# Gate/up projection: one full-bank matmul over the hi and lo activations, with weight staging and activation operands moved into the mixer pool

A Trainium2 kernel in Tile, reviewed for correctness before it was run.

## The reference

~~~python
import math
import jax, jax.numpy as jnp
from jax import lax
import numpy as np
D_MODEL = 2048
BATCH = 1
SEQ = 512
DEPTH = 1
HEAD_DIM = 128
MIX_WIDTH = D_MODEL
A_HEADS = MIX_WIDTH // (2 * HEAD_DIM)
B_HEADS = MIX_WIDTH // (2 * HEAD_DIM)
A_WIDTH = A_HEADS * HEAD_DIM
B_WIDTH = B_HEADS * HEAD_DIM
DIFF_DIM = HEAD_DIM // 2
IN_WIDTH = 3 * A_WIDTH + 3 * B_WIDTH
DILATED_CONFIGS = ((128, 1), (512, 4), (2048, 16))
ROPE_THETA = 500000.0
ROPE_FRACTION = 4
D_FF = ((-(-8 * D_MODEL // 3) + 255) // 256) * 256
Q_BLOCK = 128
RMS_EPS = 1e-6
SUBLN_EPS = 1e-5
NEG_INF = -1e30
kernel_name = 'hybrid_dilated_diff_attn_encoder_block'
def rmsnorm(x, g, eps=RMS_EPS):
    xf = x.astype(jnp.float32)
    y = xf * lax.rsqrt(jnp.mean(xf * xf, axis=-1, keepdims=True) + eps)
    return (y * g.astype(jnp.float32)).astype(x.dtype)
def rope_tables(seq, rot_dim):
    inv_freq = ROPE_THETA ** (-jnp.arange(0, rot_dim, 2, dtype=jnp.float32) / rot_dim)
    ang = jnp.arange(seq, dtype=jnp.float32)[:, None] * inv_freq[None, :]
    return jnp.cos(ang), jnp.sin(ang)
def rope(x, cos, sin):
    r2 = cos.shape[-1]
    shape = (x.shape[1],) + (1,) * (x.ndim - 3) + (r2,)
    c, s = cos.reshape(shape), sin.reshape(shape)
    x1, x2 = x[..., :r2], x[..., r2:2 * r2]
    return jnp.concatenate([x1 * c - x2 * s, x2 * c + x1 * s, x[..., 2 * r2:]], axis=-1).astype(x.dtype)
def dilated_branch(q, k, v, dil, half):
    B, S, H, Dh = q.shape
    L = S // dil
    nb = -(-L // half)
    Lp = nb * half
    def by_residue(a):
        return a.reshape(B, L, dil, H, Dh).transpose(0, 2, 3, 1, 4)
    qs = jnp.pad(by_residue(q), ((0, 0), (0, 0), (0, 0), (0, Lp - L), (0, 0))).reshape(B, dil, H, nb, half, Dh)
    kpad = ((0, 0), (0, 0), (0, 0), (half, Lp - L + half), (0, 0))
    kp = jnp.pad(by_residue(k), kpad).reshape(B, dil, H, nb + 2, half, Dh)
    vp = jnp.pad(by_residue(v), kpad).reshape(B, dil, H, nb + 2, half, Dh)
    def band(a):
        return jnp.concatenate([a[:, :, :, :-2], a[:, :, :, 1:-1], a[:, :, :, 2:]], axis=4)
    kb, vb = band(kp), band(vp)
    s = jnp.einsum('brhnqe,brhnke->brhnqk', qs, kb, preferred_element_type=jnp.float32) * (Dh ** -0.5)
    blk = jnp.arange(nb)[:, None, None]
    qa = jnp.arange(half)[None, :, None]
    kj = jnp.arange(3 * half)[None, None, :]
    kpos = blk * half - half + kj
    dist = kj - half - qa
    mask = (jnp.abs(dist) <= half) & (kpos >= 0) & (kpos < L)
    s = jnp.where(mask, s, NEG_INF)
    m = jnp.max(s, axis=-1, keepdims=True)
    p = jnp.exp(s - m)
    den = jnp.sum(p, axis=-1)
    o = jnp.einsum('brhnqk,brhnke->brhnqe', p, vb.astype(jnp.float32)) / den[..., None]
    lse = m[..., 0] + jnp.log(den)
    o = o.reshape(B, dil, H, Lp, Dh)[:, :, :, :L].transpose(0, 3, 1, 2, 4).reshape(B, S, H, Dh)
    lse = lse.reshape(B, dil, H, Lp)[:, :, :, :L].transpose(0, 3, 1, 2).reshape(B, S, H)
    return o, lse
def dilated_attention(q, k, v):
    outs, lses = [], []
    for window, dil in DILATED_CONFIGS:
        o, lse = dilated_branch(q, k, v, dil, window // (2 * dil))
        outs.append(o)
        lses.append(lse)
    w = jax.nn.softmax(jnp.stack(lses, axis=0), axis=0)
    return jnp.einsum('gbsh,gbshe->bshe', w, jnp.stack(outs, axis=0))
def diff_attention(q, k, v, lam):
    B, S, H, _, d = q.shape
    nqb = S // Q_BLOCK
    qb = q.reshape(B, nqb, Q_BLOCK, H, 2, d).transpose(1, 0, 3, 4, 2, 5)
    kt = k.transpose(0, 2, 3, 1, 4)
    vt = v.transpose(0, 2, 1, 3)
    def one_block(qblk):
        s = jnp.einsum('bhcqe,bhcke->bhcqk', qblk, kt, preferred_element_type=jnp.float32) * (d ** -0.5)
        p = jax.nn.softmax(s, axis=-1)
        a = p[:, :, 0] - lam * p[:, :, 1]
        return jnp.einsum('bhqk,bhke->bhqe', a, vt.astype(jnp.float32))
    o = lax.map(one_block, qb)
    return o.transpose(1, 0, 3, 2, 4).reshape(B, S, H, 2 * d)
def setup_inputs(seed: int = 0) -> dict:
    key = jax.random.key(seed)
    ks = jax.random.split(key, 11)
    f32 = jnp.float32
    def dense(k, shape):
        return jax.random.normal(k, shape, f32) * (shape[-2] ** -0.5)
    def gain(k, shape):
        return 1.0 + 0.02 * jax.random.normal(k, shape, f32)
    return {
        'x': jax.random.normal(ks[0], (BATCH, SEQ, D_MODEL), f32),
        'norm_attn': gain(ks[1], (DEPTH, D_MODEL)),
        'w_in': dense(ks[2], (DEPTH, D_MODEL, IN_WIDTH)),
        'lambda_qk': 0.1 * jax.random.normal(ks[3], (DEPTH, 4, DIFF_DIM), f32),
        'subln': gain(ks[4], (DEPTH, 2 * DIFF_DIM)),
        'w_out': dense(ks[5], (DEPTH, MIX_WIDTH, D_MODEL)),
        'norm_ffn': gain(ks[6], (DEPTH, D_MODEL)),
        'w_gate': dense(ks[7], (DEPTH, D_MODEL, D_FF)),
        'w_up': dense(ks[8], (DEPTH, D_MODEL, D_FF)),
        'w_down': dense(ks[9], (DEPTH, D_FF, D_MODEL)),
        'norm_final': gain(ks[10], (D_MODEL,)),
    }
def reference(x, norm_attn, w_in, lambda_qk, subln, w_out, norm_ffn, w_gate, w_up, w_down, norm_final):
    B, S, _ = x.shape
    cos_a, sin_a = rope_tables(S, HEAD_DIM // ROPE_FRACTION)
    cos_b, sin_b = rope_tables(S, DIFF_DIM // ROPE_FRACTION)
    splits = [A_WIDTH, 2 * A_WIDTH, 3 * A_WIDTH, 3 * A_WIDTH + B_WIDTH, 3 * A_WIDTH + 2 * B_WIDTH]
    for l in range(DEPTH):
        h = rmsnorm(x, norm_attn[l])
        proj = h @ w_in[l]
        qa, ka, va, qb, kb, vb = jnp.split(proj, splits, axis=-1)
        qa = rope(qa.reshape(B, S, A_HEADS, HEAD_DIM), cos_a, sin_a)
        ka = rope(ka.reshape(B, S, A_HEADS, HEAD_DIM), cos_a, sin_a)
        va = va.reshape(B, S, A_HEADS, HEAD_DIM)
        ya = dilated_attention(qa, ka, va).astype(x.dtype).reshape(B, S, A_WIDTH)
        lam_init = 0.8 - 0.6 * math.exp(-0.3 * l)
        lq = lambda_qk[l].astype(jnp.float32)
        lam = jnp.exp(jnp.sum(lq[0] * lq[1])) - jnp.exp(jnp.sum(lq[2] * lq[3])) + lam_init
        qb = rope(qb.reshape(B, S, B_HEADS, 2, DIFF_DIM), cos_b, sin_b)
        kb = rope(kb.reshape(B, S, B_HEADS, 2, DIFF_DIM), cos_b, sin_b)
        vb = vb.reshape(B, S, B_HEADS, 2 * DIFF_DIM)
        yb = diff_attention(qb, kb, vb, lam)
        yb = (rmsnorm(yb, subln[l], SUBLN_EPS) * (1.0 - lam_init)).astype(x.dtype).reshape(B, S, B_WIDTH)
        x = x + jnp.concatenate([ya, yb], axis=-1) @ w_out[l]
        h = rmsnorm(x, norm_ffn[l])
        x = x + (jax.nn.silu(h @ w_gate[l]) * (h @ w_up[l])) @ w_down[l]
    return rmsnorm(x, norm_final)
_drawn_inputs = setup_inputs
def setup_inputs(seed=0):
    import zlib
    import numpy as np
    out = dict(_drawn_inputs(seed))
    spreads = {}
    factors = {'norm_attn': 2.67,
     'lambda_qk': 8.0,
     'subln': 5.097,
     'norm_ffn': 4.218,
     'norm_final': 2.864}
    for name, (base, spread) in spreads.items():
        noise = np.random.default_rng([zlib.crc32(name.encode()), seed]).standard_normal(out[name].shape)
        drawn = base * np.exp(spread * noise) if base else spread * noise
        out[name] = __import__('jax').numpy.asarray(drawn.astype(out[name].dtype))
    for name, factor in factors.items():
        out[name] = (out[name] * factor).astype(out[name].dtype)
    return out
~~~

## The kernel before

This version passed the check below.

~~~python
import math
from contextlib import ExitStack
import numpy as np
import concourse.bass as bass
import concourse.tile as tile
from concourse import mybir
from concourse._compat import with_exitstack
F32 = mybir.dt.float32
F32R = mybir.dt.float32r
I32 = mybir.dt.int32
AF = mybir.ActivationFunctionType
OP = mybir.AluOpType
AX = mybir.AxisListType
P = 128
S = 512
D = 2048
KT = D // P
NT = S // P
H = 8
HD = 128
FF = 5632
NF = FF // P
CF = 4
NCH = NF // CF
HC = (NCH - 1) // 2
NP = KT // 2
LAST_OUT = 4 * 8 + 2 * H * 6 - 1
EPS = 1e-6
SUB_EPS = 1e-5
LAM_INIT = 0.8 - 0.6 * math.exp(0.0)
MAGIC = 0x5F3759DF
SWAP_A = [(i + 16) % 32 for i in range(32)]
SWAP_B = [(i + 8) % 16 for i in range(16)] + list(range(16, 32))
A_STEPS = "r0,p0,r1,p1,,,s0,,s1,,s2,t0,s3,t1,,t2,o0,t3,,,o1"
B_LAST = "r0,p0,r1,p1,p2,,,s0,,s1,,s2,t0,s3,t1,,t2,o0,t3,,o1,,n0,,,,n1"
WARM = 10
B_STEPS = "r0,p0,r1,p1,p2,,,s0,,s1,,s2,t0,s3,t1,,t2,o0,t3,,,o1,,,n0,,,,,,n1"
@with_exitstack
def encoder_block(ctx: ExitStack, tc: tile.TileContext, io):
    nc = tc.nc
    pe, act, dve, pool = nc.tensor, nc.scalar, nc.vector, nc.gpsimd
    ctx.enter_context(tc.manual_schedule(engines={mybir.EngineType.PE}))
    def enter(name, bufs, **kw):
        return ctx.enter_context(tc.tile_pool(name=name, bufs=bufs, **kw))
    const = enter("const", 1)
    tiny = enter("tiny", 6)
    wst = enter("wst", 3)
    wsh = enter("wsh", 3)
    wsl = enter("wsl", 3)
    psum = enter("psum", 8, space=bass.MemoryType.PSUM)
    work = enter("work", 4, side="right")
    def stage(name, bufs, side="left"):
        return tc.alloc_tile_pool(name=name, bufs=bufs, side=side, reuse_waits="tile")
    bigx = stage("bigx", KT)
    half = stage("half", 16, "right")
    early = stage("early", 1, "right")
    biga = stage("biga", KT, "right")
    pools = {}
    def bank():
        return psum.tile([P, 512], F32, name="bank")
    def a_tile(dt=F32R):
        return biga.tile([P, 1024], dt, name="at")
    def x_tile(dt=F32R):
        return bigx.tile([P, 1024], dt, name="xt")
    def w_tile():
        return work.tile([P, 512], F32, name="wk")
    def h_tile():
        return half.tile([P, 512], F32, name="hf")
    def y_tile():
        return pools["ys"].tile([P, 512], F32, name="y")
    def c_tile():
        return pools["acts"].tile([P, 1024], F32R, name="ac")
    def small(n):
        return tiny.tile([P, n], F32, name=f"sm{n}")
    order = []
    order += [io["w1"][0, 0, b] for b in range(4)]
    for h in range(2 * H):
        for b in range(2):
            order += [io["w1"][h // 2, 1 + h % 2, 2 * b + i] for i in range(2)]
            if h < 2 * H - 2:
                order.append(io["w1"][h // 2 + 1, 0, 2 * (h % 2) + b])
    for c in range(4):
        order += [io["w2"][c, b] for b in range(8)]
    for p in range(2):
        for g in range(4):
            order += [io["w4"][c, g, b] for c in range(p * HC, (p + 1) * HC) for b in range(2)]
    order += [io["w4"][NCH - 1, g, b] for g in range(4) for b in range(2)]
    ready = []
    state = {"next": 0}
    AHEAD = 1
    def fetch():
        i = len(ready)
        st = wst.tile([P, 1024], F32, name="st")
        if i >= len(order) - 8:
            hi, lo = c_tile(), c_tile()
        else:
            hi = wsh.tile([P, 1024], F32R, name="hi")
            lo = wsl.tile([P, 1024], F32R, name="lo")
        for s in (slice(0, 256), slice(256, 1024)) if i == 0 else (slice(0, 1024),):
            nc.sync.dma_start(st[:, s], order[i][:, s])
            act.copy(hi[:, s], st[:, s])
            dve.tensor_sub(lo[:, s], st[:, s], hi[:, s].bitcast(F32))
            if s.stop == 256:
                load_x(0)
        ready.append((hi, lo))
    def batch():
        i = state["next"]
        state["next"] += 1
        last = LAST_OUT if i <= LAST_OUT else len(order) - 1
        while len(ready) <= min(i + (AHEAD if i else 0), last):
            fetch()
        return ready[i]
    ident = const.tile([P, P], F32, name="ident")
    ga = const.tile([P, KT], F32, name="ga")
    gf = const.tile([P, KT], F32, name="gf")
    xh = []
    def load_x(j):
        if j:
            st = a_tile(F32)
            nc.sync.dma_start(st, io["xT"][j])
        else:
            st = first_x
            nc.sync.dma_start(st[:, 512:], io["xT"][0][:, 512:])
        for i in range(2):
            k = 2 * j + i
            src = st[:, i * 512:(i + 1) * 512]
            t = x_tile()
            act.activation(t[:, :512], src, AF.Copy, scale=ga[:, k:k + 1])
            dve.scalar_tensor_tensor(t[:, 512:], src, ga[:, k:k + 1], t[:, :512].bitcast(F32),
                                     op0=OP.mult, op1=OP.subtract)
            xh.append(t)
    def rsqrt(v, n):
        nh = small(n)
        dve.tensor_scalar_mul(nh, v, -0.5)
        y = small(n)
        dve.tensor_scalar(y.bitcast(I32), v.bitcast(I32), 1, None, op0=OP.logical_shift_right)
        dve.tensor_scalar(y.bitcast(I32), y.bitcast(I32), -1, MAGIC, op0=OP.mult, op1=OP.add)
        for _ in range(3):
            t = small(n)
            if n == 1:
                dve.scalar_tensor_tensor(t, y, nh, y, op0=OP.mult, op1=OP.mult)
            else:
                dve.tensor_mul(t, y, y)
                dve.tensor_mul(t, t, nh)
            y2 = small(n)
            dve.scalar_tensor_tensor(y2, t, 1.5, y, op0=OP.add, op1=OP.mult)
            y = y2
        return y
    def spread(cols, n=NT):
        b = bank()
        for t in range(n):
            pe.transpose(b[:, t * P:(t + 1) * P], cols[:, t:t + 1].to_broadcast([P, P]), ident)
        return b
    def mm3(out, lh, ll, rh, rl, start, stop, **kw):
        pe.matmul(out, lh, rh, start=start, stop=False, **kw)
        pe.matmul(out, lh, rl, start=False, stop=False, **kw)
        pe.matmul(out, ll, rh, start=False, stop=stop, **kw)
    rstd = const.tile([P, NT], F32, name="rstd")
    tabs = {}
    def tables():
        rb = spread(rstd)
        for n in ("ca", "sa", "cb", "sb"):
            rows = 32 if n == "sa" else P
            t = early.tile([P, 512], F32, name=n)
            nc.sync.dma_start(t[:rows], io[n])
            dve.tensor_mul(t[:rows], t[:rows], rb[:rows])
            tabs[n] = t
    def first(b):
        nc.sync.dma_start(ident, io["ident"])
        ssq = const.tile([P, 2 * NT], F32, name="ssq")
        for t in range(NT):
            for j in range(2):
                xt = a_tile(F32)
                nc.sync.dma_start(xt, io["x"][t * P:(t + 1) * P, j * 1024:(j + 1) * 1024])
                act.activation(xt, xt, AF.Square, accum_out=ssq[:, 2 * t + j:2 * t + j + 1])
                yield
                yield
        v = small(NT)
        sv = ssq.rearrange("p (t j) -> p t j", j=2)
        dve.tensor_add(v, sv[:, :, 0], sv[:, :, 1])
        dve.tensor_scalar(v, v, 1.0 / D, EPS, op0=OP.mult, op1=OP.add)
        dve.tensor_copy(rstd, rsqrt(v, NT))
        keep_v(0, b)
        for _ in range(5):
            yield
        tables()
    def unit_v(p):
        b = [bank(), bank()]
        for kb in range(4):
            wh, wl = batch()
            for k4 in range(4):
                k = kb * 4 + k4
                if p == 0 and k % 2 == 0 and k < KT - 2:
                    load_x(k // 2 + 1)
                    if k == 0:
                        fetch()
                ws = slice(k4 * 256, (k4 + 1) * 256)
                for t in range(NT):
                    xs = slice(t * P, (t + 1) * P)
                    mm3(b[t // 2][:, (t % 2) * 256:(t % 2 + 1) * 256],
                        xh[k][:, xs], xh[k][:, 512 + t * P:512 + (t + 1) * P], wh[:, ws], wl[:, ws],
                        start=k == 0 and t % 2 == 0, stop=k == KT - 1, skip_group_check=True)
                yield
        if p == 0:
            side.append(first(b))
        else:
            keep_v(p, b)
    def keep_v(p, b):
        vh, vl = a_tile(), a_tile()
        for t in range(NT):
            src = b[t // 2][:, (t % 2) * 256:(t % 2 + 1) * 256]
            o = slice(t * 256, (t + 1) * 256)
            act.activation(vh[:, o], src, AF.Copy, scale=rstd[:, t:t + 1])
            dve.scalar_tensor_tensor(vl[:, o], src, rstd[:, t:t + 1], vh[:, o].bitcast(F32),
                                     op0=OP.mult, op1=OP.subtract)
        vpair[p] = (vh, vl)
    vpair = {}
    def rope(b, group):
        m, sw = w_tile(), w_tile()
        rows = 32 if group == "a" else P
        dve.tensor_mul(m, b, tabs["c" + group])
        dve.stream_shuffle(sw[:rows], b[:rows], SWAP_A if group == "a" else SWAP_B)
        dve.tensor_mul(sw[:rows], sw[:rows], tabs["s" + group][:rows])
        dve.tensor_add(m[:rows], m[:rows], sw[:rows])
        return m
    def unit_qk(h):
        bq, bk = bank(), bank()
        for kb in range(4):
            wh, wl = batch()
            for k4 in range(4):
                k = kb * 4 + k4
                for j, b in enumerate((bq, bk)):
                    ws = slice(k4 * 256 + j * P, k4 * 256 + (j + 1) * P)
                    mm3(b, wh[:, ws], wl[:, ws], xh[k][:, :512], xh[k][:, 512:],
                        start=k == 0, stop=k == KT - 1)
                yield
        side.append((attend_a if h < H else attend_b)(h, bq, bk))
    def unit_head(h):
        qk = unit_qk(h)
        if h % 2 == 0 and h < 2 * H - 2:
            values_of[0] = unit_v(h // 2 + 1)
        for i in range(KT):
            next(qk)
            yield
            if h < 2 * H - 2 and i % 8 == 7:
                for _ in range(4):
                    next(values_of[0])
                    yield
        for _ in qk:
            pass
        if h % 2 and h < 2 * H - 2:
            for _ in values_of[0]:
                pass
    values_of = {}
    mixes, done = {}, set()
    def transposed(pt, prob, qt):
        b = bank()
        for j in range(NT):
            pe.transpose(b[:, j * P:(j + 1) * P], prob[:, j * P:(j + 1) * P], ident)
        o = slice((qt % 2) * P, (qt % 2 + 1) * P)
        bv = b.rearrange("p (j q) -> p j q", j=NT)
        th = pt[0].rearrange("p (j q) -> p j q", j=NT)[:, :, o]
        tl = pt[1].rearrange("p (j q) -> p j q", j=NT)[:, :, o]
        act.copy(th, bv)
        dve.tensor_sub(tl, bv, th.bitcast(F32))
    def values(h, pt):
        vh, vl = vpair[h // 2]
        b = bank()
        for j in range(NT):
            vs = slice(j * 256 + (h % 2) * P, j * 256 + (h % 2 + 1) * P)
            ps = slice(j * 256, (j + 1) * 256)
            mm3(b[:, :256], vh[:, vs], vl[:, vs], pt[0][:, ps], pt[1][:, ps],
                start=j == 0, stop=j == NT - 1)
        return b
    def attend_a(h, *banks):
        prob, pts, qk, mid = {}, {}, [], {}
        def turned(i):
            mid[i] = rope(banks[i], "a")
        def parts(i):
            t = a_tile()
            act.copy(t[:, :512], mid[i])
            dve.tensor_sub(t[:, 512:], mid[i], t[:, :512].bitcast(F32))
            qk.append(t)
        def scores(qt):
            q, k = qk
            b = bank()
            qs = slice(qt * P, (qt + 1) * P)
            mm3(b, q[:, qs], q[:, 512 + qt * P:512 + (qt + 1) * P], k[:, :512], k[:, 512:],
                start=True, stop=True)
            e = w_tile()
            nmx, den, r = small(1), small(1), small(1)
            o = (NT - 1 - qt) * P
            dve.tensor_tensor_reduce(e, b, bias[:, o:o + 512], -1.0, 3.0e38, OP.add, OP.min, nmx)
            act.activation(e, e, AF.Exp, bias=nmx, scale=-1.0, accum_out=den)
            dve.reciprocal(r, den)
            dve.tensor_scalar_mul(e, e, r)
            prob[qt] = e
        def turn(qt):
            if qt % 2 == 0:
                pts[qt // 2] = (a_tile(), a_tile())
            transposed(pts[qt // 2], prob.pop(qt), qt)
        def out(i):
            b = values(h, pts[i])
            act.copy(mixes[h][:, i * 256:(i + 1) * 256], b[:, :256])
        mixes[h] = h_tile()
        for step in A_STEPS.split(","):
            for a in step.split():
                {"r": turned, "p": parts, "s": scores, "t": turn, "o": out}[a[0]](int(a[1]))
            yield
        done.add(h)
    def attend_b(h, *banks):
        prob, pts, qk, mid = {}, {}, [], {}
        lo, hi = slice(0, 64), slice(64, 128)
        c0, c1 = slice(0, 512), slice(512, 1024)
        def turned(i):
            mid[i] = rope(banks[i], "b")
        def parts(i):
            if i == 0:
                m, q = mid[0], a_tile()
                act.copy(q[lo, c0], m[lo])
                act.copy(q[hi, c1], m[hi])
                dve.tensor_sub(q[hi, c0], m[lo], q[lo, c0].bitcast(F32))
                dve.tensor_sub(q[lo, c1], m[hi], q[hi, c1].bitcast(F32))
                qk.append(q)
            elif i == 1:
                m, kh = mid[1], a_tile()
                act.copy(kh[lo, c0], m[lo])
                act.copy(kh[hi, c1], m[hi])
                act.copy(kh[hi, c0], m[lo])
                act.copy(kh[lo, c1], m[hi])
                qk.append(kh)
            else:
                m, kh, kl = mid[1], qk[1], a_tile()
                dve.tensor_sub(kl[lo, c0], m[lo], kh[lo, c0].bitcast(F32))
                dve.tensor_sub(kl[hi, c1], m[hi], kh[hi, c1].bitcast(F32))
                act.copy(kl[hi, c0], kl[lo, c0].bitcast(F32))
                act.copy(kl[lo, c1], kl[hi, c1].bitcast(F32))
                qk.append(kl)
        def scores(qt):
            q, kh, kl = qk
            e = a_tile(F32)
            nmx, r = small(2), small(1)
            for c in range(2):
                b = bank()
                qs = slice(c * 512 + qt * P, c * 512 + (qt + 1) * P)
                cs = slice(c * 512, (c + 1) * 512)
                pe.matmul(b, q[:, qs], kh[:, cs], start=True, stop=False)
                pe.matmul(b, q[:, qs], kl[:, cs], start=False, stop=True)
                dve.tensor_reduce(nmx[:, c:c + 1], b, axis=AX.X, op=OP.max, negate=True)
                act.activation(e[:, cs], b, AF.Exp, bias=nmx[:, c:c + 1],
                               accum_out=dens[:, 4 * c + qt:4 * c + qt + 1])
            dve.reciprocal(r, dens[:, 4 + qt:5 + qt])
            dve.scalar_tensor_tensor(r, r, nlam, dens[:, qt:qt + 1], op0=OP.mult, op1=OP.mult)
            dve.scalar_tensor_tensor(e[:, :512], e[:, 512:], r, e[:, :512], op0=OP.mult, op1=OP.add)
            prob[qt] = e
        def turn(qt):
            if qt % 2 == 0:
                pts[qt // 2] = (a_tile(), a_tile())
            transposed(pts[qt // 2], prob.pop(qt), qt)
        def out(i):
            b = values(h, pts[i])
            o = slice(i * 256, (i + 1) * 256)
            act.copy(mixes[h][:, o], b[:, :256])
            act.activation(sq[:, o], b[:, :256], AF.Square)
        def norm(i):
            if i == 0:
                b = bank()
                for t in range(NT):
                    pe.matmul(b[:, t:t + 1], sq[:, t * P:(t + 1) * P], ones, start=t == 0, stop=t == NT - 1,
                              skip_group_check=True)
                u, v = small(NT), small(NT)
                dve.scalar_tensor_tensor(u, dens[:, :NT], SUB_EPS, dens[:, :NT], op0=OP.mult, op1=OP.mult)
                dve.scalar_tensor_tensor(v, b[:, :NT], 1.0 / HD, u, op0=OP.mult, op1=OP.add)
                prob["r"] = rsqrt(v, NT)
            else:
                b = spread(prob["r"])
                dve.scalar_tensor_tensor(mixes[h], mixes[h], gsub, b, op0=OP.mult, op1=OP.mult)
        mixes[h] = h_tile()
        sq = w_tile()
        dens = tiny.tile([P, 2 * NT], F32, name="dens")
        for step in (B_STEPS if h < 2 * H - 1 else B_LAST).split(","):
            for a in step.split():
                {"r": turned, "p": parts, "s": scores, "t": turn, "o": out, "n": norm}[a[0]](int(a[1]))
            yield
        done.add(h)
    rest = {}
    ssq2 = const.tile([P, 16], F32, name="ssq2")
    x1t = {}
    def unit_out(c):
        xr = []
        b = [bank() for _ in range(NT)]
        for kb in range(8):
            wh, wl = batch()
            if kb == 6:
                for t in range(NT):
                    piece = w_tile()
                    nc.sync.dma_start(piece, io["x"][t * P:(t + 1) * P, c * 512:(c + 1) * 512])
                    xr.append(piece)
            for k2 in range(2):
                k = kb * 2 + k2
                if c == 0:
                    while k not in done:
                        advance()
                    m = pools["mx"].tile([P, 1024], F32R, name=f"m{k}")
                    act.copy(m[:, :512], mixes[k])
                    dve.tensor_sub(m[:, 512:], mixes[k], m[:, :512].bitcast(F32))
                    mixes[k] = m
                m = mixes[k]
                ws = slice(k2 * 512, (k2 + 1) * 512)
                for t in range(NT):
                    mm3(b[t], m[:, t * P:(t + 1) * P], m[:, 512 + t * P:512 + (t + 1) * P], wh[:, ws], wl[:, ws],
                        start=k == 0, stop=k == KT - 1)
                yield
        if c == 0:
            after_attention()
        for t in range(NT):
            y = y_tile()
            dve.tensor_add(y, b[t], xr[t])
            act.activation(xr[t], y, AF.Square, accum_out=ssq2[:, t * 4 + c:t * 4 + c + 1])
            act.dma_start(x1_kept[t, c], y)
            rest[t, c] = y
        side.append(turn_x(c))
    def after_attention():
        for p in (biga, early, half):
            p.release()
        pools["ys"] = stage("ys", 6, "right")
        pools["mk"] = stage("mk", 1, "right")
        pools["xa"] = stage("xa", 1, "right")
    x1_kept = tc.dram_tile((NT, 4, P, 512), F32, name="x1_kept")
    acts_kept = tc.dram_tile((NF, P, 512), F32, name="acts_kept")
    r2 = const.tile([P, NT], F32, name="r2")
    def turn_x(c):
        for _ in range(3 if c < 3 else 1):
            yield
        for i in range(2 * c, 2 * c + 2):
            raw = pools["mk"].tile([P, 1024], F32, name="raw").rearrange("p (a q) -> p a q", a=4)
            sums = pools["mk"].tile([P, 1024], F32, name="sums").rearrange("p (a q) -> p a q", a=4)
            for j in range(2):
                k = 2 * i + j
                q = k % 4
                b = bank()
                for n, t in enumerate((2, 3, 0, 1) if j == 0 else range(NT)):
                    pe.transpose(b[:, n * P:(n + 1) * P], rest[t, c][:, q * P:(q + 1) * P], ident)
                act.activation(raw[:, 2 * j:2 * j + 2].rearrange("p a q -> p (a q)"), b, AF.Copy,
                               scale=gf[:, k:k + 1])
                yield
            cp = pools["xa" if i < 6 else "xb"].tile([P, 7, 512], F32R, name=f"cp{i}")
            dve.tensor_sub(sums[:, 0::2], raw[:, 1::2], raw[:, 0:1].to_broadcast([P, 2, 256]))
            dve.scalar_tensor_tensor(sums[:, 1], sums[:, 0], -1.0, raw[:, 3], op0=OP.mult, op1=OP.subtract)
            dve.scalar_tensor_tensor(sums[:, 3], sums[:, 1], -1.0, raw[:, 2], op0=OP.mult, op1=OP.subtract)
            for o, src in ((slice(0, 3), raw[:, 1:4]), (slice(3, 7), sums)):
                act.copy(cp[:, o, :256], src)
                dve.tensor_sub(cp[:, o, 256:], src, cp[:, o, :256].bitcast(F32))
            x1t[i] = cp
            yield
        if c == 3:
            v = small(NT)
            dve.tensor_reduce(v, ssq2.rearrange("p (t c) -> p t c", t=NT), axis=AX.X, op=OP.add)
            dve.tensor_scalar(v, v, 1.0 / D, EPS, op0=OP.mult, op1=OP.add)
            dve.tensor_copy(r2, rsqrt(v, NT))
            yield
            yield
            b = spread(r2)
            dve.tensor_copy(rb2, b)
    rb2 = const.tile([P, 512], F32, name="rb2")
    acts = {}
    PRODUCTS = ("11", "s2", "s3", "s1", "12", "22", "s4")
    OPERAND = {"11": 0, "12": 1, "s4": 2, "s1": 3, "s2": 4, "s3": 5, "22": 6}
    made, raws, ring = [], {}, [0]
    def load_gu(f):
        w = {}
        for j, n in enumerate(("11", "22", "21", "12")):
            w[n] = wst.tile([P, 1024], F32, name="st") if n == "21" else pools["raw"].tile([P, 1024], F32, name="rw")
            nc.sync.dma_start(w[n], io["w3"][f, j])
        raws[f] = w
    def make_gu(f, n):
        if n == "11":
            if f == 0:
                load_gu(0)
            if f + 1 < NF:
                load_gu(f + 1)
        w = raws[f]
        if n == "s2":
            w["s3"] = wst.tile([P, 1024], F32, name="st")
            dve.tensor_add(w["s3"], w["11"], w["21"])
            w["s1"] = w["21"]
            dve.tensor_add(w["s1"], w["21"], w["22"])
            w["s2"] = w["11"]
            dve.tensor_add(w["s2"], w["s1"], w["11"])
        elif n == "s4":
            w["s4"] = w["s2"]
            dve.tensor_add(w["s4"], w["s2"], w["12"])
        i = ring[0]
        ring[0] += 1
        near = i % 5 < 2
        hi = (pools["gh"] if near else wsh).tile([P, 1024], F32R, name="hi")
        lo = (pools["gl"] if near else wsl).tile([P, 1024], F32R, name="lo")
        act.copy(hi, w[n])
        dve.tensor_sub(lo, w[n], hi.bitcast(F32))
        made.append((hi, lo))
    def made_gu(f, i):
        while len(made) <= min(f * 7 + i + (3 if f or i else 0), NF * 7 - 1):
            make_gu(*divmod_gu(len(made)))
        return made[f * 7 + i]
    def divmod_gu(j):
        return j // 7, PRODUCTS[j % 7]
    def unit_gu(f):
        al, be, gm, de = bank(), bank(), bank(), bank()
        into = {"11": al, "s2": be, "s3": gm, "s1": de, "12": al, "22": gm, "s4": de}
        s = slice(0, 256)
        u2, g = w_tile(), w_tile()
        t = w_tile()
        def product(i, pairs):
            n = PRODUCTS[i]
            wh, wl = made_gu(f, i)
            o = into[n][:, s]
            for p in pairs:
                x = x1t[p][:, OPERAND[n]]
                ws = slice(p * P, (p + 1) * P)
                mm3(o, wh[:, ws], wl[:, ws], x[:, :256], x[:, 256:], start=p == 0 and i < 4,
                    stop=p == NP - 1, skip_group_check=True)
        def after(i):
            if i == 0:
                act.copy(u2[:, s], al[:, s])
            elif i == 1:
                dve.tensor_add(u2[:, s], be[:, s], u2[:, s])
            elif i == 2:
                dve.tensor_add(t[:, s], gm[:, s], u2[:, s])
            elif i == 3:
                dve.tensor_add(g[:, 256:], de[:, s], t[:, s])
            elif i == 5:
                dve.tensor_add(g[:, s], gm[:, s], u2[:, s])
            elif i == 6:
                dve.tensor_add(t[:, 256:], de[:, s], u2[:, s])
        if f == 0:
            for i in range(4):
                product(i, range(6))
                yield
                if i:
                    yield
                    yield
            while side:
                advance()
            for i in range(4):
                product(i, range(6, 8))
                after(i)
                yield
        else:
            for i in range(4):
                product(i, range(8))
                after(i)
                yield
        for i in range(4, 7):
            product(i, range(8))
            after(i)
            if f == NF - 1 and i == 4:
                for n in range(2):
                    act_tile(n)
                    fetch()
            yield
        dve.tensor_mul(g, g, rb2)
        act.activation(g, g, AF.Silu, scale=-1.0)
        dve.tensor_mul(g[:, s], al[:, s], g[:, s])
        dve.tensor_mul(g[:, 256:], g[:, 256:], t[:, 256:])
        nc.sync.dma_start(acts_kept[f], g)
    def act_tile(f):
        if f not in acts:
            src = y_tile()
            nc.sync.dma_start(src, acts_kept[f])
            a = pools["mk"].tile([P, 1024], F32R, name=("raw", "sums")[f]) if f < 2 else c_tile()
            act.copy(a[:, :512], src)
            dve.tensor_sub(a[:, 512:], src, a[:, :512].bitcast(F32))
            acts[f] = a
        return acts[f]
    def load_rest():
        for t in range(NT):
            for c in range(4):
                y = pools["rest"].tile([P, 512], F32, name=f"rest{t}{c}")
                nc.sync.dma_start(y, x1_kept[t, c])
                rest[t, c] = y
    def to_rest(t, g, b):
        dve.scalar_tensor_tensor(rest[t, g], b, r2[:, t:t + 1], rest[t, g], op0=OP.mult, op1=OP.add)
    def unit_dn(p, g):
        b = [bank() for _ in range(NT)]
        fs = range(p * HC * CF, (p + 1) * HC * CF)
        for f in fs:
            if f % 2 == 0:
                w = batch()
            if g == 0:
                act_tile(min(f + 1, fs[-1]))
            elif g == 3:
                act_tile(min(fs[-1] + 1 + (f - fs[0]) // 5, NF - 1))
            a = act_tile(f)
            ws = slice((f % 2) * 512, (f % 2 + 1) * 512)
            for t in range(NT):
                mm3(b[t], a[:, t * P:(t + 1) * P], a[:, 512 + t * P:512 + (t + 1) * P],
                    w[0][:, ws], w[1][:, ws], start=f == fs[0], stop=f == fs[-1])
            yield
        for t in range(NT):
            to_rest(t, g, b[t])
    def unit_last():
        w = [batch() for _ in range(8)]
        for t in range(NT):
            for g in range(4):
                b = bank()
                for f in range(CF):
                    a, (wh, wl) = act_tile((NCH - 1) * CF + f), w[g * 2 + f // 2]
                    ws = slice((f % 2) * 512, (f % 2 + 1) * 512)
                    mm3(b, a[:, t * P:(t + 1) * P], a[:, 512 + t * P:512 + (t + 1) * P],
                        wh[:, ws], wl[:, ws], start=f == 0, stop=f == CF - 1)
                yield
                to_rest(t, g, b)
                finish(t, g)
    gfin = []
    def load_gfin():
        for j in range(2):
            t = c_tile().bitcast(F32)
            nc.sync.dma_start(t, io["gfin"][:, j * 1024:(j + 1) * 1024].to_broadcast([P, 1024]))
            gfin.append(t)
    ssq3 = const.tile([P, 16], F32, name="ssq3")
    so_far = {}
    def finish(t, g):
        y = rest[t, g]
        jk = w_tile()
        col = ssq3[:, t * 4 + g:t * 4 + g + 1]
        act.activation(jk, y, AF.Square, accum_out=col)
        dve.tensor_mul(y, y, gfin[g // 2][:, (g % 2) * 512:(g % 2 + 1) * 512])
        v = small(1)
        dve.scalar_tensor_tensor(v, col, 1.0 / D, so_far.get(t, epsc), op0=OP.mult, op1=OP.add)
        so_far[t] = v
        if g == 3:
            r = rsqrt(v, 1)
            for c in range(4):
                if c % 2:
                    act.activation(rest[t, c], rest[t, c], AF.Copy, scale=r)
                else:
                    dve.tensor_scalar_mul(rest[t, c], rest[t, c], r)
                nc.sync.dma_start(io["out"][t * P:(t + 1) * P, c * 512:(c + 1) * 512], rest[t, c])
    side = []
    def advance():
        for g in list(side):
            try:
                next(g)
            except StopIteration:
                side.remove(g)
    def drive(unit, rate=1):
        for _ in unit:
            for _ in range(rate):
                advance()
    warm = early.tile([P, 512], mybir.dt.bfloat16, name="warm")
    dve.memset(warm, 0.0)
    wb = bank()
    for i in range(WARM):
        pe.matmul(wb, warm[:, :P], warm, start=i == 0, stop=i == WARM - 1)
    epsc = const.tile([P, 1], F32, name="epsc")
    dve.memset(epsc, EPS)
    act.activation(small(1), epsc, AF.Exp)
    first_x = a_tile(F32)
    nc.sync.dma_start(first_x[:, :512], io["xT"][0][:, :512])
    nc.sync.dma_start(ga, io["ga"])
    drive(unit_v(0))
    bias = early.tile([P, 896], F32, name="bias")
    nc.sync.dma_start(bias, io["bias"])
    nc.sync.dma_start(gf, io["gf"])
    gsub = const.tile([P, 1], F32, name="gsub")
    nc.sync.dma_start(gsub, io["subln"])
    dve.tensor_scalar_mul(gsub, gsub, 1.0 - LAM_INIT)
    ones = const.tile([P, 1], F32, name="ones")
    dve.memset(ones, 1.0)
    lam = early.tile([P, 4 * 64], F32, name="lam")
    nc.sync.dma_start(lam, io["lambda_qk"].to_broadcast([P, 256]))
    dots = const.tile([P, 2], F32, name="dots")
    for i in range(2):
        dve.tensor_mul(lam[:, i * 128:i * 128 + 64], lam[:, i * 128:i * 128 + 64], lam[:, i * 128 + 64:i * 128 + 128])
        dve.tensor_reduce(dots[:, i:i + 1], lam[:, i * 128:i * 128 + 64], axis=AX.X, op=OP.add)
    act.activation(dots, dots, AF.Exp)
    nlam = const.tile([P, 1], F32, name="nlam")
    dve.tensor_sub(nlam, dots[:, 1:2], dots[:, 0:1])
    dve.tensor_scalar_add(nlam, nlam, -LAM_INIT)
    for h in range(2 * H):
        drive(unit_head(h))
    bigx.release()
    pools["mx"] = stage("mx", 1)
    for c in range(4):
        drive(unit_out(c), 2 if c == 0 else 1)
    pools["mx"].release()
    for n, k in (("raw", 6), ("gh", 2), ("gl", 2), ("xb", 1)):
        pools[n] = stage(n, k)
    for f in range(NF):
        drive(unit_gu(f))
    for n in ("xb", "gl", "gh", "raw", "xa"):
        pools[n].release()
    pools["acts"] = stage("acts", 28)
    pools["rest"] = stage("rest", 1, "right")
    load_rest()
    for p in range(2):
        for g in range(4):
            drive(unit_dn(p, g))
    load_gfin()
    drive(unit_last())
    for n in ("acts", "rest", "mk", "ys"):
        pools[n].release()
def _layout(inputs):
    f = {k: np.ascontiguousarray(v) for k, v in inputs.items()}
    x = f["x"][0]
    a = {"x": x, "xT": np.ascontiguousarray(x.T.reshape(8, 2, P, S).transpose(0, 2, 1, 3)).reshape(8, P, 1024)}
    a["ga"] = np.ascontiguousarray(f["norm_attn"][0].reshape(KT, P).T)
    a["gf"] = np.ascontiguousarray(f["norm_ffn"][0].reshape(KT, P).T)
    a["subln"] = f["subln"].reshape(P, 1)
    a["gfin"] = f["norm_final"].reshape(1, D)
    a["lambda_qk"] = f["lambda_qk"].reshape(1, 256)
    w = f["w_in"][0].reshape(4, 4, P, 2, 3, 4, 2, HD)
    w1 = np.empty((2, 4, 3, 4, P, 4, 2, HD), np.float32)
    w1[:, :, 0] = w[:, :, :, :, 2].transpose(3, 4, 0, 2, 1, 5, 6)
    for h in range(2):
        w1[:, :, 1 + h] = w[:, :, :, :, :2, :, h].transpose(3, 5, 0, 2, 1, 4, 6)
    a["w1"] = w1.reshape(H, 3, 4, P, 1024)
    a["w2"] = np.ascontiguousarray(
        f["w_out"][0].reshape(8, 2, P, 4, 512).transpose(3, 0, 2, 1, 4)).reshape(4, 8, P, 1024)
    pair = lambda w, j: w.reshape(NP, 2, P, NF, P)[:, j].transpose(2, 1, 0, 3).reshape(NF, P, 1024)
    up, gate = f["w_up"][0], f["w_gate"][0]
    a["w3"] = np.ascontiguousarray(np.stack([pair(up, 0), pair(gate, 1), pair(gate, 0), pair(up, 1)], axis=1))
    a["w4"] = np.ascontiguousarray(
        f["w_down"][0].reshape(NCH, 2, 2, P, 4, 512).transpose(0, 4, 1, 3, 2, 5)).reshape(NCH, 4, 2, P, 1024)
    def rope(rot, dim):
        inv = np.power(500000.0, -np.arange(0, rot, 2) / rot).astype(np.float32)
        ang = np.arange(S, dtype=np.float32)[None, :] * inv[:, None]
        c, s = np.cos(ang.astype(np.float64)), np.sin(ang.astype(np.float64))
        cc = np.concatenate([c, c, np.ones((dim - rot, S))]) * dim ** -0.25
        ss = np.concatenate([-s, s, np.zeros((dim - rot, S))]) * dim ** -0.25
        return cc.astype(np.float32), ss.astype(np.float32)
    ca, sa = rope(32, 128)
    cb, sb = rope(16, 64)
    a["ca"], a["sa"] = ca, np.ascontiguousarray(sa[:32])
    a["cb"], a["sb"] = np.concatenate([cb, cb]), np.concatenate([sb, sb])
    dist = np.abs(np.arange(896)[None, :] - 384 - np.arange(P)[:, None])
    count = (dist <= 64).astype(np.float64)
    count += (dist <= 256) & (dist % 4 == 0)
    count += (dist <= 1024) & (dist % 16 == 0)
    a["bias"] = np.where(count > 0, np.log(np.maximum(count, 1)), -1e30).astype(np.float32)
    a["ident"] = np.eye(P, dtype=np.float32)
    return a
def _build(arrays):
    import concourse.bacc as bacc
    nc = bacc.Bacc("TRN2", target_bir_lowering=False, num_devices=1, dynamic_dma_scratch_size=1024)
    io = {n: nc.dram_tensor(n, a.shape, mybir.dt.from_np(a.dtype), kind="ExternalInput").ap()
          for n, a in arrays.items()}
    io["out"] = nc.dram_tensor("out", (S, D), F32, kind="ExternalOutput").ap()
    with tile.TileContext(nc) as tc:
        encoder_block(tc, io)
    return nc
def kernel(**inputs):
    from concourse.bass_utils import run_bass_kernel_spmd as run
    arrays = _layout({k: np.asarray(v) for k, v in inputs.items()})
    nc = _build(arrays)
    r = run(nc, [arrays], core_ids=[0])
    return r.results[0]["out"].reshape(1, S, D)
~~~

## The change

Each Winograd product of the gate/up stage now streams the 512-wide hi|lo operand against the high weights in one matmul, then adds the low-weight product to the left half only. The two halves of each bank are summed during evacuation. The attention-mix pool stays open through the gate/up stage, so its slots hold the raw weights, two hi/lo weight pairs and the last two activation operands. The first gate/up weights can therefore be loaded and split while the last output-projection column is still running. Small buffers (`rb2`, `warm`, `lam`) move into other pools to pay for the larger pool.

~~~diff
--- before.py
+++ after.py
@@ -390,8 +390,13 @@
         xr = []
         b = [bank() for _ in range(NT)]
         for kb in range(8):
             wh, wl = batch()
+            if c == 3 and kb == 4:
+                load_gu(0)
+            if c == 3 and kb == 7:
+                for n in PRODUCTS[:2]:
+                    make_gu(0, n)
             if kb == 6:
                 for t in range(NT):
                     piece = w_tile()
                     nc.sync.dma_start(piece, io["x"][t * P:(t + 1) * P, c * 512:(c + 1) * 512])
@@ -400,9 +405,9 @@
                 k = kb * 2 + k2
                 if c == 0:
                     while k not in done:
                         advance()
-                    m = pools["mx"].tile([P, 1024], F32R, name=f"m{k}")
+                    m = mix_tile(k)
                     act.copy(m[:, :512], mixes[k])
                     dve.tensor_sub(m[:, 512:], mixes[k], m[:, :512].bitcast(F32))
                     mixes[k] = m
                 m = mixes[k]
@@ -412,21 +417,34 @@
                         start=k == 0, stop=k == KT - 1)
                 yield
         if c == 0:
             after_attention()
+        if c == 3:
+            for n in PRODUCTS[2:4]:
+                make_gu(0, n)
         for t in range(NT):
             y = y_tile()
             dve.tensor_add(y, b[t], xr[t])
             act.activation(xr[t], y, AF.Square, accum_out=ssq2[:, t * 4 + c:t * 4 + c + 1])
             act.dma_start(x1_kept[t, c], y)
             rest[t, c] = y
         side.append(turn_x(c))
+    def place(i, dt=F32):
+        return pools["mx"].tile([P, 1024], dt, name=f"m{i}")
+    def mix_tile(k):
+        if k < 10:
+            return place(k, F32R)
+        j, i = divmod(k - 10, 3)
+        if i == 0:
+            mix_tile.last = pools["mx"].tile([P, 7, 512], F32R, name=f"w{j}")
+        return mix_tile.last[:, 2 * i:2 * i + 2].rearrange("p a q -> p (a q)")
     def after_attention():
         for p in (biga, early, half):
             p.release()
-        pools["ys"] = stage("ys", 6, "right")
+        pools["ys"] = stage("ys", 5, "right")
         pools["mk"] = stage("mk", 1, "right")
         pools["xa"] = stage("xa", 1, "right")
+        pools["rb2"] = pools["mk"].tile([P, 512], F32, name="rb2")
     x1_kept = tc.dram_tile((NT, 4, P, 512), F32, name="x1_kept")
     acts_kept = tc.dram_tile((NF, P, 512), F32, name="acts_kept")
     r2 = const.tile([P, NT], F32, name="r2")
     def turn_x(c):
@@ -443,9 +461,10 @@
                     pe.transpose(b[:, n * P:(n + 1) * P], rest[t, c][:, q * P:(q + 1) * P], ident)
                 act.activation(raw[:, 2 * j:2 * j + 2].rearrange("p a q -> p (a q)"), b, AF.Copy,
                                scale=gf[:, k:k + 1])
                 yield
-            cp = pools["xa" if i < 6 else "xb"].tile([P, 7, 512], F32R, name=f"cp{i}")
+            at = (pools["xa"], f"cp{i}") if i < 6 else (pools["mx"], f"w{i - 6}")
+            cp = at[0].tile([P, 7, 512], F32R, name=at[1])
             dve.tensor_sub(sums[:, 0::2], raw[:, 1::2], raw[:, 0:1].to_broadcast([P, 2, 256]))
             dve.scalar_tensor_tensor(sums[:, 1], sums[:, 0], -1.0, raw[:, 3], op0=OP.mult, op1=OP.subtract)
             dve.scalar_tensor_tensor(sums[:, 3], sums[:, 1], -1.0, raw[:, 2], op0=OP.mult, op1=OP.subtract)
             for o, src in ((slice(0, 3), raw[:, 1:4]), (slice(3, 7), sums)):
@@ -460,24 +479,26 @@
             dve.tensor_copy(r2, rsqrt(v, NT))
             yield
             yield
             b = spread(r2)
-            dve.tensor_copy(rb2, b)
-    rb2 = const.tile([P, 512], F32, name="rb2")
+            dve.tensor_copy(pools["rb2"], b)
     acts = {}
     PRODUCTS = ("11", "s2", "s3", "s1", "12", "22", "s4")
     OPERAND = {"11": 0, "12": 1, "s4": 2, "s1": 3, "s2": 4, "s3": 5, "22": 6}
     made, raws, ring = [], {}, [0]
+    at = [0]
     def load_gu(f):
         w = {}
         for j, n in enumerate(("11", "22", "21", "12")):
-            w[n] = wst.tile([P, 1024], F32, name="st") if n == "21" else pools["raw"].tile([P, 1024], F32, name="rw")
+            if n == "21":
+                w[n] = wst.tile([P, 1024], F32, name="st")
+            else:
+                w[n] = place(at[0] % 6)
+                at[0] += 1
             nc.sync.dma_start(w[n], io["w3"][f, j])
         raws[f] = w
     def make_gu(f, n):
         if n == "11":
-            if f == 0:
-                load_gu(0)
             if f + 1 < NF:
                 load_gu(f + 1)
         w = raws[f]
         if n == "s2":
@@ -491,11 +512,11 @@
             w["s4"] = w["s2"]
             dve.tensor_add(w["s4"], w["s2"], w["12"])
         i = ring[0]
         ring[0] += 1
-        near = i % 5 < 2
-        hi = (pools["gh"] if near else wsh).tile([P, 1024], F32R, name="hi")
-        lo = (pools["gl"] if near else wsl).tile([P, 1024], F32R, name="lo")
+        j = i % 5
+        hi = place(6 + j, F32R) if j < 2 else wsh.tile([P, 1024], F32R, name="hi")
+        lo = place(8 + j, F32R) if j < 2 else wsl.tile([P, 1024], F32R, name="lo")
         act.copy(hi, w[n])
         dve.tensor_sub(lo, w[n], hi.bitcast(F32))
         made.append((hi, lo))
     def made_gu(f, i):
@@ -506,33 +527,41 @@
         return j // 7, PRODUCTS[j % 7]
     def unit_gu(f):
         al, be, gm, de = bank(), bank(), bank(), bank()
         into = {"11": al, "s2": be, "s3": gm, "s1": de, "12": al, "22": gm, "s4": de}
-        s = slice(0, 256)
-        u2, g = w_tile(), w_tile()
-        t = w_tile()
+        left, right = slice(0, 256), slice(256, 512)
+        u2, t = w_tile(), w_tile()
+        both = pools["mk"].tile([P, 1024], F32, name=("raw", "sums")[f % 2]).rearrange("p (h n q) -> p h n q", h=2, n=2)
+        g, up = y_tile(), y_tile()
         def product(i, pairs):
             n = PRODUCTS[i]
             wh, wl = made_gu(f, i)
-            o = into[n][:, s]
+            o = into[n]
             for p in pairs:
                 x = x1t[p][:, OPERAND[n]]
                 ws = slice(p * P, (p + 1) * P)
-                mm3(o, wh[:, ws], wl[:, ws], x[:, :256], x[:, 256:], start=p == 0 and i < 4,
-                    stop=p == NP - 1, skip_group_check=True)
+                pe.matmul(o, wh[:, ws], x, start=p == 0 and i < 4, stop=False, skip_group_check=True)
+                pe.matmul(o[:, left], wl[:, ws], x[:, left], start=False, stop=p == NP - 1, skip_group_check=True)
         def after(i):
             if i == 0:
-                act.copy(u2[:, s], al[:, s])
+                act.copy(u2, al)
             elif i == 1:
-                dve.tensor_add(u2[:, s], be[:, s], u2[:, s])
+                dve.tensor_add(u2, be, u2)
             elif i == 2:
-                dve.tensor_add(t[:, s], gm[:, s], u2[:, s])
+                dve.tensor_add(t, gm, u2)
             elif i == 3:
-                dve.tensor_add(g[:, 256:], de[:, s], t[:, s])
+                dve.tensor_add(both[:, 1].rearrange("p n q -> p (n q)"), de, t)
+            elif i == 4:
+                act.copy(up[:, left], al[:, right])
+                dve.tensor_add(up[:, left], al[:, left], up[:, left])
             elif i == 5:
-                dve.tensor_add(g[:, s], gm[:, s], u2[:, s])
+                dve.tensor_add(both[:, 0].rearrange("p n q -> p (n q)"), gm, u2)
+                dve.tensor_add(g.rearrange("p (h q) -> p h q", h=2), both[:, :, 0], both[:, :, 1])
+                dve.tensor_mul(g, g, pools["rb2"])
+                act.activation(g, g, AF.Silu, scale=-1.0)
             elif i == 6:
-                dve.tensor_add(t[:, 256:], de[:, s], u2[:, s])
+                dve.tensor_add(t, de, u2)
+                dve.tensor_add(up[:, right], t[:, left], t[:, right])
         if f == 0:
             for i in range(4):
                 product(i, range(6))
                 yield
@@ -557,12 +586,9 @@
                 for n in range(2):
                     act_tile(n)
                     fetch()
             yield
-        dve.tensor_mul(g, g, rb2)
-        act.activation(g, g, AF.Silu, scale=-1.0)
-        dve.tensor_mul(g[:, s], al[:, s], g[:, s])
-        dve.tensor_mul(g[:, 256:], g[:, 256:], t[:, 256:])
+        dve.tensor_mul(g, g, up)
         nc.sync.dma_start(acts_kept[f], g)
     def act_tile(f):
         if f not in acts:
             src = y_tile()
@@ -646,9 +672,9 @@
     def drive(unit, rate=1):
         for _ in unit:
             for _ in range(rate):
                 advance()
-    warm = early.tile([P, 512], mybir.dt.bfloat16, name="warm")
+    warm = w_tile().bitcast(mybir.dt.bfloat16)[:, :512]
     dve.memset(warm, 0.0)
     wb = bank()
     for i in range(WARM):
         pe.matmul(wb, warm[:, :P], warm, start=i == 0, stop=i == WARM - 1)
@@ -666,9 +692,9 @@
     nc.sync.dma_start(gsub, io["subln"])
     dve.tensor_scalar_mul(gsub, gsub, 1.0 - LAM_INIT)
     ones = const.tile([P, 1], F32, name="ones")
     dve.memset(ones, 1.0)
-    lam = early.tile([P, 4 * 64], F32, name="lam")
+    lam = w_tile()[:, :4 * 64]
     nc.sync.dma_start(lam, io["lambda_qk"].to_broadcast([P, 256]))
     dots = const.tile([P, 2], F32, name="dots")
     for i in range(2):
         dve.tensor_mul(lam[:, i * 128:i * 128 + 64], lam[:, i * 128:i * 128 + 64], lam[:, i * 128 + 64:i * 128 + 128])
@@ -682,14 +708,11 @@
     bigx.release()
     pools["mx"] = stage("mx", 1)
     for c in range(4):
         drive(unit_out(c), 2 if c == 0 else 1)
-    pools["mx"].release()
-    for n, k in (("raw", 6), ("gh", 2), ("gl", 2), ("xb", 1)):
-        pools[n] = stage(n, k)
     for f in range(NF):
         drive(unit_gu(f))
-    for n in ("xb", "gl", "gh", "raw", "xa"):
+    for n in ("mx", "xa"):
         pools[n].release()
     pools["acts"] = stage("acts", 28)
     pools["rest"] = stage("rest", 1, "right")
     load_rest()
~~~

## The check

The check is the build for the chip, then a run in the instruction-level simulator with its race detector on. The run must end, and the outputs must be finite and agree with the reference within bounds. The ways it can end:

A. it passes
B. a data race: two accesses to the same memory (SBUF, PSUM or DRAM) that nothing orders, a PSUM bank conflict among them
C. a semaphore race: a wait that different increments can meet, or an increment or clear that is not ordered with a wait and can change what the wait sees
D. deadlock or hang: instructions wait on each other for ever, whether the build finds the cycle, the simulator stops, or the run times out
E. NaN or inf turns up in an output or on the way
F. wrong values: finite, but they differ from the reference by more than the check allows
G. a read of memory that was never written or still holds another tile's data, or an access out of bounds
H. the build refuses the kernel: no space, an operand or instruction that the hardware rules do not allow, or a check of the builder such as low-precision accumulation
I. the chip stops the program with an error

## The review, before the run

**SBUF space.** `mx` grows from 64 KiB to 68 KiB: ten 4 KiB `m` tags and two 14 KiB `w` tags. It coexists with `half`, `early` and `biga`. Removing `rb2` from `const` frees 2 KiB, and moving `warm` and `lam` out of `early` frees 1 KiB each.
- With 32-byte padding, left is 108,288 B and right is 118,272 B, so 226,560 B in total. The old peak was the same number.
- Gate/up phase: `ys` 10 KiB, `mk` 10 KiB and `xa` 84 KiB beside the 68 KiB `mx`, about 223,000 B.
- Down phase: about 215,000 B.
- Release order `mx`, `xa` respects both stacks.

**Reuse of `mx` tags, one slot each.**
- `load_gu(0)` at `c == 3`, `kb == 4` takes m0–m2, last read at k=0..2.
- At `kb == 7`, `load_gu(1)` takes m3–m5, and the hi/lo pairs take m6/m8 and m7/m9. These were last read at k≤9, and k has reached 13.
- `w0` and `w1` carry k=10..15 and become cp6/cp7 only in `turn_x(3)`, after every unit_out matmul.
- `place(at[0] % 6)` alternates 0–2 and 3–5, so f+2 reuses f's slots once s4 of f is made.

**Early reuse at f=0.** Index 5 ("22") wants m6 while `product(0, range(6, 8))` is still to come. PE order puts that product before product 4, and nothing earlier on PE needs index 5. The old two-slot `gh` had the same wait.

**`wst`, three slots.** At `kb == 7` the live tiles are 21 of f=0, 21 of f=1 and s3 of f=0, exactly three. The last w2 fetch happened at `kb == 6`. `wsh` holds kb7, s3 and s1, then "12" when kb7 is finished.

**`mk` tags.** `both` takes its slot at its first write in `after(3)`. For f=0 that follows all of turn_x's raw and sums tiles.

The place that deserves the least trust is f=43. `act_tile(1)` asks for "sums" at i=4 while `both` of f=43 still has accesses at i=5. The copy waits for `after(5)`, which needs gm, u2 and a `ys` slot for g. `ys` must hold up43, src0, src1 and g43, so four of five, and f=42's tiles drain on their own. PE does not wait on that copy, and ACT and DVE are not manually ordered, so the wait resolves.

**PSUM.** Each accumulator uses its own full 2 KiB bank. The first matmul starts over all 512 columns, and the second adds to the left 256. The Trainium skill's "PSUM — Partial Sum Buffer" page says start clears the bank's bits and later matmuls accumulate where bits are set, so both halves accumulate correctly. The second pass into al, gm and de has start false. The right half never sees `stop=True`, but `skip_group_check=True` is set. The existing `norm` matmuls likewise leave three columns without a stop before reading them.

Every DVE op has one PSUM input. In `after(4)` the ACT read and the DVE read of al are ordered through `up[:, left]`. At most eight banks serve two consecutive f.

**Algebra.** Left holds wh·xh + wl·xh and right holds wh·xl, so left + right equals the old mm3.
- u2 = 11 + s2; `both[:, 1]` = de + gm + u2; `both[:, 0]` = gm(+22) + u2.
- up left = al and up right = de(+s4) + u2, all as before.
- The `p h n q` view sums over n, giving g with token halves in the old order. rb2 and Silu apply only to the gate, unchanged.

**Uninitialised reads.** `both`, `g`, `up` and cp are fully written. The seventh chunk of the mix `w` tiles is never read. `warm` clears exactly the 512 bf16 columns it reads.

**Names.** `at` in `turn_x` is local and does not touch the counter list. No leftover `s` remains in `unit_gu`. The size-changing `bitcast` in `warm` is new; a refusal there would be a build error.

Chances: A 0.87, B 0.02, C 0.01, D 0.04, E 0.005, F 0.015, G 0.01, H 0.025, I 0.005.
Forecast: A

## The result

The version passed the check. It also gave the right result on a Trainium2 chip.

## Why

The run passed and the chip agreed, but no variant was run. Every slip named below is therefore reasoned and not run.

**Hi and lo halves in one bank.** `pe.matmul(o, wh[:, ws], x, start=p == 0 and i < 4, ...)` covers all 512 columns. The next matmul touches only `o[:, left]` with `start=False`. The Trainium skill's PSUM page says that a starting matmul clears the bits of the whole bank, and that later ones add where a bit is set. The starting matmul itself sets the bits of both halves, so the right half goes on accumulating over p = 1..7. It also does so in the second pass, i = 4..6, where start is false. Had the low-weight matmul also started at p = 0, it would have cleared the right half's bits, and p = 1 would have overwritten that half.

**Summing the halves.** Left holds wh·xh + wl·xh and right holds wh·xl. All the combining in `u2`, `t` and `both` is linear, so the halves may be added last. `both[:, :, 0]` plus `both[:, :, 1]` sums over n and keeps the order of the token halves. The sum precedes `Silu`, as it must. For `up`, al's halves and `t`'s halves are added explicitly.

**Slots of `mx`.** Each tag has one slot.
- At `c == 3`, `kb == 4`, `load_gu(0)` takes m0 to m2, whose last reads are k = 0..2.
- At `kb == 7`, `load_gu(1)` and two products take m3 to m9, last read by k = 9, while k = 13 has already been written in the code.
- w0 and w1 hold k = 10..15. They become cp6 and cp7 in `turn_x(3)`, which is appended after all matmuls of column 3.

**Tags of `mk`.** `both` for f = 0 is requested before `turn_x(3)` requests its own raw tiles. It is first written in `after(3)`, behind `while side: advance()`. A slot is given at the first write, so the raw tiles come first. A write to `both` placed ahead of the last first write of those raw tiles would have taken the slot before it.

**The last f.** The holder of "sums" is `both` of f = 43, first written at i = 3. The waiter is the copy in `act_tile(1)`, written at i = 4. The holder's last access is the sum into `g` at i = 5, later in the code than the waiter. That sum needs banks gm, `u2` and a `ys` slot, and none of these comes from the waiting copy. Until it runs, up43 and the source of `act_tile(1)` stay held, so with g43 three `ys` slots are needed and there are five. No PE instruction before that point reads the waiting tile, and ACT and DVE are not under the manual schedule. Two `ys` slots would have closed a cycle.

**Space.** At the first column of the output projection the left side is 108,288 bytes and the right 118,272, together 226,560. That equals the previous version's peak. With `rb2`, `warm` and `lam` left where they were, the sum would be 230,656, above the 229,376 bytes of a partition.

**Not settled.** The numerical margin and the scheduler's actual order on ACT and DVE are not shown. That the builder would refuse the larger layout follows from arithmetic only.

## On a chip

A simulator pass leaves open whether the PSUM accumulate bits on silicon follow the rule the half-width second matmul relies on; the skill's PSUM page warns that a mistake there gives wrong numbers without an error. Here the correct result on a Trainium2 chip closes that for the run made. Nothing shown speaks of speed or of repeated runs.

## The review in hindsight

The forecast was right. The deciding step was to take each reused slot and place its last reader against its new first writer: "last read at k≤9, and k has reached 13" for the early weights, and "`both` takes its slot at its first write in `after(3)`" for the shared raw and sums tags.

The doubtful place, f = 43, was worked out with a count and not merely asserted. That count, "four of five", is cautious: the source of `act_tile(0)` can drain once "raw" is free, so this wait needs three slots. The conclusion does not change.

The PSUM step was also sound. It checked that the starting matmul covers the full 512 columns, and it found a precedent for the missing stop in the `norm` matmuls of the version that had passed. The one item left open, the size-changing `bitcast` for `warm`, was accepted by the build.

## What to carry to other kernels

When a pool is kept open so that later tiles can reuse its tags, list for every tag the last reader in code order and the first writer of the next tile; where the reader stands later, check that nothing it needs comes from the waiting write. When a narrow matmul follows a wide one into the same PSUM bank, check that only the first wide one of the group carries the start flag, since a start clears the bits of the whole bank in the quadrants it writes. When tags or buffers move between pools, add up both sides of SBUF at each phase.
